# A change to a kernel

A Trainium2 kernel in raw Bass. Each change is traced through the code before it is run; then its result is given, and at the end why.

## The inputs

From the reference program:

~~~python
D_MODEL = 1024
BATCH = 1
SEQ = 256
DEPTH = 2
GRID_W = 64
Q_BLOCK = 128
EPS = 1e-6
MIN_FORGET = 1e-20
A_HEADS = 6
A_KV_HEADS = 2
A_GROUP = A_HEADS // A_KV_HEADS
A_HEAD_DIM = 64
A_AXIS_DIM = A_HEAD_DIM // 2
ROPE_THETA = 10000.0
A_WIDTH = A_HEADS * A_HEAD_DIM
A_KV_WIDTH = A_KV_HEADS * A_HEAD_DIM
B_HEADS = 4
B_HEAD_DIM = 48
B_V_DIM = 2 * B_HEAD_DIM
B_QK_WIDTH = B_HEADS * 2 * B_HEAD_DIM
B_WIDTH = B_HEADS * B_V_DIM
C_HEADS = 4
C_KEY_DIM = 64
C_VAL_DIM = 64
C_KEY_WIDTH = C_HEADS * C_KEY_DIM
C_VAL_WIDTH = C_HEADS * C_VAL_DIM
C_CHUNK = 16
D_MIX = A_WIDTH + B_WIDTH + C_VAL_WIDTH
IN_SPLITS = (A_WIDTH, A_KV_WIDTH, A_KV_WIDTH,
             B_QK_WIDTH, B_QK_WIDTH, B_WIDTH,
             C_KEY_WIDTH, C_KEY_WIDTH, C_KEY_WIDTH, C_VAL_WIDTH, C_VAL_WIDTH)
IN_COLS = A_WIDTH + 2 * A_KV_WIDTH + 2 * B_QK_WIDTH + B_WIDTH + 3 * C_KEY_WIDTH + 2 * C_VAL_WIDTH
D_FF = 2816
CONV_W = 3
MIX_WIDTH = D_MODEL
GROUP_WIDTH = MIX_WIDTH // 4
MIX_HEAD_DIM = 64
def setup_inputs(seed=0):
    out = dict(first_inputs(seed))
    for name, value in second_inputs(seed + 1).items():
        if name != "x":
            out[name + "_2"] = value
    return out
def setup_inputs(seed=0):
    import zlib
    import numpy as np
    out = dict(_drawn_inputs(seed))
    spreads = {}
    factors = {'a_q_norm': 8.0,
     'a_k_norm': 8.0,
     'b_q_norm': 3.301,
     'b_k_norm': 3.329,
     'b_sub_norm': 3.078,
     'c_out_norm': 4.299,
     'conv_b': 2.855,
     'mla_q_norm_2': 8.0,
     'mla_kv_norm_2': 7.128,
     'cf_dw_b_2': 4.908,
     'cf_ln_g_2': 7.369,
     'cf_ln_b_2': 7.287,
     'swa_sinks_2': 8.0,
     'mix_norm_g_2': 5.044}
    for name, (base, spread) in spreads.items():
        noise = np.random.default_rng([zlib.crc32(name.encode()), seed]).standard_normal(out[name].shape)
        drawn = base * np.exp(spread * noise) if base else spread * noise
        out[name] = __import__('jax').numpy.asarray(drawn.astype(out[name].dtype))
    for name, factor in factors.items():
        out[name] = (out[name] * factor).astype(out[name].dtype)
    return out
~~~

## The kernel

This version passes the check below. Parts that the changes do not touch are left out, as marked.

~~~python
import math
from collections import Counter
from contextlib import ExitStack
import numpy as np
import concourse.bass as bass
from concourse import mybir
from concourse.alu_op_type import AluOpType as ALU
F32 = mybir.dt.float32
F32R = mybir.dt.float32r
I32 = mybir.dt.int32
U32 = mybir.dt.uint32
ACT = mybir.ActivationFunctionType
AX = mybir.AxisListType
P = 128
SEQ = 256
TT = SEQ // P
D = 1024
# ... lines 18 to 24 left out
A_HEADS, A_KV, A_DIM = 6, 2, 64
B_HEADS, B_DIM = 4, 48
B_V = 2 * B_DIM
# ... lines 28 to 37 stand in the diff
COL_ORDER = (2, 3, 4, 5, 0, 1)
ROW2 = [(768, 416), (1696, 512)]
# ... lines 40 to 43 left out
M_QK = M_NOPE + M_ROPE
CF_K = 31
S_HEADS, S_KV, S_DIM, WINDOW = 4, 2, 64, 128
PH, NK, TOPK = 8, 128, 16
LEVELS = [1, 2, 4, 8, 16, 32, 64]
SLOTS = 4
class Chain:
    def __init__(self, sem):
        self.sem, self.n = sem, 0
    def link(self, eng, ins):
        self.mark(ins)
        self.settle(eng)
    def mark(self, ins):
        ins.then_inc(self.sem, 1)
        self.n += 1
    def settle(self, eng):
        eng.wait_ge(self.sem, self.n)
class Kernel:
    def __init__(self, nc, ctx, ins, out):
        self.nc, self.ctx, self.ins, self.out = nc, ctx, ins, out
# ... lines 64 to 72 left out
        self.ident = self.sb("ident", [P, P], F32)
# ... lines 74 to 96 left out
    def new_scope(self):
        self.stale += list(self.sems.values())
# ... lines 99 to 110 left out
        dst = self.raw[:, p % SLOTS, 0:2 * width]
# ... lines 112 to 169 left out
def bcast_mid(ap, n):
    v = ap.unsqueeze(len(ap.shape) - 1)
    return v.to_broadcast([*ap.shape[:-1], n, ap.shape[-1]])
def bcast_last(ap, n):
    return ap.unsqueeze(len(ap.shape)).to_broadcast([*ap.shape, n])
EARLY = 4
class TurnEntry:
    def __init__(self, K, name, src, gain, ps, add=None):
        self.K, self.src, self.gain, self.add = K, src, gain, add
        self.ps = ps.rearrange("p b (c s) -> p (b c) s", s=SEQ)
        self.k0 = K.half
        self.added, self.turned, self.hi_done, self.lo_done = (
            K.sem(f"{name}_{s}") for s in ("added", "turned", "hi_done", "lo_done"))
# ... lines 183 to 199 left out
        A, hi = self.K.nc.scalar, self.K.hT_hi
# ... lines 201 to 217 left out
        V, hi, lo = self.K.nc.vector, self.K.hT_hi, self.K.hT_lo
# ... lines 219 to 229 left out
    def __init__(self, K, ctx, name, gain, ps, junk, add=None):
# ... lines 231 to 234 left out
        self.squared, self.root, self.scaled = (K.sem(f"{name}_{s}") for s in ("squared", "root", "scaled"))
# ... lines 236 to 244 left out
        A = self.K.nc.scalar
# ... lines 246 to 259 left out
        K, V = self.K, self.K.nc.vector
# ... lines 261 to 274 left out
        self.bias = bias
# ... lines 276 to 282 left out
        self.mean_done, self.centre_done, self.root, self.scaled = (
            K.sem(f"{name}_{s}") for s in ("mean_done", "centre_done", "root", "scaled"))
# ... lines 285 to 294 left out
        A = self.K.nc.scalar
# ... lines 296 to 314 left out
        K, V = self.K, self.K.nc.vector
        link = lambda ins: K.dve.link(dve, ins)
# ... lines 317 to 344 left out
        K, V, x = self.K, self.K.nc.vector, self.src
# ... lines 346 to 357 left out
def project(K, name, blocks, rows_dst, tiles, cols_dst, entry, acc, col, after=(), also=None, beside=None,
# ... lines 359 to 363 left out
    row_free = [K.sem(f"{name}_row{t}_free") for t in range(TT)]
# ... lines 365 to 369 left out
    AHEAD = 2
# ... lines 371 to 578 left out
def attention(K, ctx, name, groups, probs, beside=None):
# ... lines 580 to 586 left out
    top = K.sb(f"{name}_max", [P, n, 2], F32, ctx)
    low = K.sb(f"{name}_neg_max", [P, n, 2], F32, ctx)
    snk = K.sb(f"{name}_sink_exp", [P, n, 2], F32, ctx)
    scores_done, max_done, exp_done, p_done, turn_done, turn_out, pv_done = (
        K.sem(f"{name}_{s}") for s in ("scores_done", "max_done", "exp_done", "p_done", "turn_done",
                                       "turn_out", "pv_done"))
    with nc.Block() as block:
        @block.tensor
        def _(pe):
            def scores(g):
                if g >= 3:
                    pe.wait_ge(exp_done, g - 2)
                for u in range(2):
                    ins = nc.tensor.matmul(s_ps[:, g % 3, u, :], groups[g]["q"][u], groups[g]["k"][u],
                                           start=True, stop=True)
                ins.then_inc(scores_done, 1)
            def turn(g):
                if groups[g]["mix"] is None:
                    pe.wait_ge(exp_done, g + 1)
                else:
                    pe.wait_ge(p_done, g + 1)
                if g >= 2:
                    pe.wait_ge(turn_out, g - 1)
                for u in range(1 if groups[g]["mix"] is not None else 2):
                    for c in range(TT):
                        ins = nc.tensor.transpose(t_ps[:, g % 2, u, c, :], p_sb[:, g % 3, u, c * P:(c + 1) * P],
                                                  K.ident[:])
                ins.then_inc(turn_done, 1)
            def values(g):
                pe.wait_ge(turn_out, g + 1)
                for u in range(1 if groups[g]["mix"] is not None else 2):
                    for c in range(TT):
                        ins = nc.tensor.matmul(groups[g]["out"][u], pt_sb[:, g % 2, u, c, :], groups[g]["v"][u](c),
                                               start=(c == 0), stop=(c == TT - 1))
                ins.then_inc(pv_done, 1)
# ... lines 622 to 644 left out
        def _(dve):
            def biggest(g, gr):
                dve.wait_ge(scores_done, g + 1)
                if gr["bias"] is None:
                    K.dve.link(dve, nc.vector.tensor_reduce(top[:, g, :], s_ps[:, g % 3], AX.X, ALU.max))
                    nc.vector.tensor_scalar(low[:, g, :], top[:, g, :], -gr["scale"], None,
                                            ALU.mult).then_inc(max_done, 1)
                    return
                if g >= 3:
                    dve.wait_ge(exp_done, g - 2)
                if len(gr["bias"].shape) == 2:
                    for u in range(2):
                        ins = nc.vector.scalar_tensor_tensor(s_sb[:, g % 3, u, :], s_ps[:, g % 3, u, :], gr["scale"],
                                                             gr["bias"], ALU.mult, ALU.add)
                else:
                    ins = nc.vector.scalar_tensor_tensor(s_sb[:, g % 3], s_ps[:, g % 3], gr["scale"],
                                                         gr["bias"], ALU.mult, ALU.add)
                K.dve.link(dve, ins)
                K.dve.link(dve, nc.vector.tensor_reduce(top[:, g, :], s_sb[:, g % 3], AX.X, ALU.max))
                if gr["sink"] is not None:
                    K.dve.link(dve, nc.vector.tensor_tensor(top[:, g, :], top[:, g, :], gr["sink"], ALU.max))
                nc.vector.tensor_scalar(low[:, g, :], top[:, g, :], -1.0, None, ALU.mult).then_inc(max_done, 1)
            def combine(g, gr):
                dve.wait_ge(exp_done, g + 1)
                if gr["sink"] is not None:
                    K.dve.link(dve, nc.vector.tensor_tensor(probs[:, g, :], probs[:, g, :], snk[:, g, :], ALU.add))
                ins = nc.vector.reciprocal(probs[:, g, :], probs[:, g, :])
                if gr["mix"] is None:
                    ins.then_inc(p_done, 1)
                    return
                K.dve.link(dve, ins)
                nc.vector.tensor_scalar(p_sb[:, g % 3, 0, :], p_sb[:, g % 3, 0, :], probs[:, g, 0:1], None, ALU.mult)
                K.dve.link(dve, nc.vector.tensor_tensor(probs[:, g, 1:2], probs[:, g, 1:2], gr["mix"], ALU.mult))
                nc.vector.scalar_tensor_tensor(p_sb[:, g % 3, 0, :], p_sb[:, g % 3, 1, :], probs[:, g, 1:2],
                                               p_sb[:, g % 3, 0, :], ALU.mult, ALU.add).then_inc(p_done, 1)
# ... lines 680 to 696 left out
def turn_heads(K, ctx, name, sources, dst):
    nc = K.nc
    ps = K.ps(f"{name}_ps", [P, 4, 2, SEQ], ctx)
    turned, out_even, out_odd = K.sem(f"{name}_turned"), K.sem(f"{name}_even_out"), K.sem(f"{name}_odd_out")
# ... lines 701 to 726 left out
def head_norm(K, ctx, name, jobs):
    nc = K.nc
    root, ready = K.sem(f"{name}_root_done"), K.sem(f"{name}_sums_done")
    heads = sum(j[3] for j in jobs)
    ms = K.sb(f"{name}_ms", [P, TT, heads], F32, ctx)
    rt = K.sb(f"{name}_rms", [P, TT, heads], F32, ctx)
    with nc.Block() as block:
        @block.vector
        def _(dve):
# ... lines 736 to 745 left out
            dve.wait_ge(root, len(jobs))
# ... lines 747 to 761 left out
        def _(act):
            h0 = 0
            for i, (src, dst, gain, h, w, eps, extra) in enumerate(jobs):
                act.wait_ge(ready, i + 1)
                nc.scalar.activation(rt[:, :, h0:h0 + h], ms[:, :, h0:h0 + h], ACT.Sqrt, scale=1.0 / w,
                                     bias=K.eps[:, 0:1] if eps == EPS1 else K.eps[:, 1:2]).then_inc(root, 1)
# ... lines 768 to 782 left out
def by_token(banks):
    return banks.rearrange("p (t h) n -> p t h n", h=2)
# ... lines 785 to 788 left out
    for b, (_, w) in enumerate(ROW1):
# ... lines 790 to 792 left out
class Beside:
# ... lines 794 to 799 left out
    def rest(self):
        while self.due is not None:
            self.due = next(self.steps, None)
def two_sides(bank, first, apart, m):
# ... lines 804 to 817 stand in the diff
        sb = lambda n, s, d=F32: K.sb(n, s, d, ctx)
        self.logits, self.out_gain, self.qk_gain = cols[:, 104:108], cols[:, 108:116], cols[:, 116:118]
        self.lconst, self.gains = sb("p1_consts", [P, 4]), sb("p1_rows", [P, I["rows1"].shape[1]])
        self.rows, self.chans = sb("row_products", [P, TT, ROW1_W]), sb("col_products", [P, COL1[1] // P, SEQ])
        self.cos_sin, self.alibi = sb("axial_cos_sin", [P, 2, TT, 256]), sb("alibi", [P, TT, B_HEADS, SEQ])
# ... lines 823 to 829 left out
        self.E, self.X = five(wide[:, 0:2048]), five(wide[:, 2048:4096])
        self.bT = wide[0:B_DIM, :].rearrange("p (h n) -> p h n", h=4 * B_HEADS)
        self.AT, self.across = sb("c_AT", [P, 2, 4, P]), sb("c_across", [P, 2, 4, P])
        self.oc, self.sg = sb("c_o", [P, TT, 256]), sb("c_silu_g", [P, TT, 256])
        self.qk = self.big.rearrange("p a h s -> p (a h s)").rearrange("p (t n) -> p t n", t=TT)
        self.rope = self.small.rearrange("p a h s -> p (a h s)").rearrange("p (x n w) -> p x n w", x=2, w=16)
        self.qkr, self.aT = sb("a_qk_turned", [P, TT, self.WA]), sb("a_T", [A_DIM, A_HEADS + A_KV, SEQ])
        self.bqk, self.ob = sb("b_qk", [P, TT, 2 * self.WB]), sb("b_out_rows", [P, TT, B_HEADS * B_V])
        self.lam = sb("b_lam", [P, 2 * B_DIM + 8])
        self.nlam = self.lam[:, 2 * B_DIM + 4:2 * B_DIM + 5]
        self.ms, self.rt = sb("mean_squares", [P, 4, TT, 16]), sb("root_mean_squares", [P, 4, TT, 16])
        self.p, self.pt = sb("att_exp", [P, 3, 2, SEQ]), sb("att_probs_T", [P, 2, 2, TT, P])
        self.top, self.low = sb("att_max", [P, 14, 2]), sb("att_neg_max", [P, 14, 2])
        self.sums, self.rec, self.ratio = sb("att_sums", [P, 14, 2]), sb("att_recip", [P, 14, 2]), sb("att_ratio", [P, 8, 1])
        self.mix = mix
        self.S = {n: K.sem(f"mid_{n}") for n in (
            "rows_in", "consts_in", "lb1", "lb2", "sig", "f", "ln", "key", "k0", "q", "x0", "logf", "lt_turned", "lt_out",
            "sums", "exp", "X", "prod", "placed", "zeros", "silu_g", "ms", "root", "dots", "exp_lam", "heads_ready",
            "s_in", "s_out", "max", "p_done", "t_in", "t_out", "pv", "o_done", "o_free", "mixed", "hi", "oc")}
        self.row_free, self.col_free, self.out_gains = K.sem("in1_row_free"), K.sem("in1_col_free"), K.sem("mid_out_gain")
# ... lines 850 to 857 left out
        self.s_bank = lambda job: left[:, job % 2].rearrange("p (u n) -> p u n", u=2)
        self.t_bank, self.o_bank = left[:, 2], left[:, 3]
# ... lines 860 to 887 left out
        K, I, l, S = self.K, self.I, self.l, self.S
# ... lines 889 to 891 left out
        for dst, src in ((self.gains[:], layer_vec(I["rows1"], l).partition_broadcast(P)),
                         (self.lconst[:], layer_vec(I["lconst"], l).partition_broadcast(P))):
# ... lines 894 to 903 left out
    def scalar(self, act):
        K, A, used = self.K, self.K.nc.scalar, self.K.sem("w_used")
# ... lines 906 to 932 left out
    def tensor(self, pe):
# ... lines 934 to 938 left out
        for v, k in enumerate(self.moments()):
# ... lines 940 to 950 left out
            elif k is not None:
# ... lines 952 to 955 left out
                if h == 0:
                    pe.wait_ge(self.S["t_out"], self.MIX_JOB[c] + 1)
# ... lines 958 to 962 left out
    def tensor_steps(self, pe):
        K, S, T, HT = self.K, self.S, self.K.nc.tensor, self.HT
        four = self.banks[:, 2:4].rearrange("p a (j n) -> p a j n", j=4)
        ident = K.ident[:]
# ... lines 967 to 983 left out
        def sums(i):
            m = self.LV[i]
            for hh in range(HT):
# ... lines 987 to 1001 left out
                ins.then_inc(S["sums"], 1)
# ... lines 1003 to 1010 left out
        for i in range(len(self.LV)):
            yield 21 + 2 * i
            pe.wait_ge(S["X"], i + 1)
# ... lines 1014 to 1016 left out
            product(lambda r, hh, cs: self.X[r, i % 2, hh, 1, cs], lambda r, hh, cs: self.X[r, i % 2, hh, 0, cs],
                    cross=(self.LV[i] == P))
            if i + 2 < len(self.LV):
                yield 22 + 2 * i
# ... lines 1021 to 1031 stand in the diff
        ins.then_inc(S["o_done"], 1)
        def turn_heads_job(job, src, d):
            if job >= 2:
                pe.wait_ge(S["s_out"], job - 1)
            else:
                pe.wait_ge(S["exp"], 2 * (len(self.LV) - 1))
            dst = self.s_bank(job)
            for u in range(2):
# ... lines 1040 to 1067 stand in the diff
                for c in range(TT):
                    ins = T.matmul(self.o_bank[:, c0:c0 + w], self.pt[:, g % 2, u, c, :], v(c),
                                   start=(c == 0), stop=(c == TT - 1))
# ... lines 1071 to 1138 stand in the diff
        yield 3
        act.wait_ge(S["lb1"], 1)
        A.activation(lb[:, 8:12], lb[:, 4:8], ACT.Exp).then_inc(S["lb2"], 1)
# ... lines 1142 to 1147 left out
        for x in (self.big, self.small):
            A.activation(flat(x), flat(x), ACT.Ln).then_inc(S["ln"], 1)
        yield 15
        act.wait_ge(self.col_free, 6)
        A.activation(self.q[:], self.chans[:, 0:HT, :], ACT.Silu).then_inc(S["q"], 1)
        act.wait_ge(S["key"], 1)
        for d in range(2):
            ins = A.activation(self.blk(self.X[:, 0, :, 1, :], 1, d), self.blk(self.key[:, d], 1, d), ACT.Copy)
        ins.then_inc(S["x0"], 1)
        yield 18
# ... lines 1158 to 1166 stand in the diff
                act.wait_ge(S["sums"], 2 * (i - 1) + hh + 1)
                if i >= 2:
                    act.wait_ge(S["X"], i - 1)
                A.activation(self.E[:, i % 2, hh].rearrange("p s n -> p (s n)"), self.banks[:, hh],
                             ACT.Exp).then_inc(S["exp"], 1)
            if i == 4:
# ... lines 1173 to 1186 stand in the diff
                ins = A.activation(dst, self.s_bank(job)[0:d], ACT.Copy)
            else:
                ins = A.activation(dst, self.s_bank(job)[0:d], ACT.Copy, scale=gain)
            ins.then_inc(S["s_out"], 1)
# ... lines 1191 to 1206 stand in the diff
            act.wait_ge(S["t_in"], job + 1)
            act.wait_ge(K.sem("w_used"), self.k0h + self.n_in)
            src = self.t_bank.rearrange("p (c n) -> p c n", c=2)
            for i, c in enumerate(chunks):
                gain = self.mix_gain(c)
                if gain is None:
# ... lines 1213 to 1249 stand in the diff
        return self.b_gain[:, c - 3:c - 2] if c < 6 else self.out_gain[:, c:c + 1]
    def vector_steps(self, dve):
        K, S, V, HT = self.K, self.S, self.K.nc.vector, self.HT
        mark, settle = K.dve.mark, lambda: K.dve.settle(dve)
        link = lambda ins: K.dve.link(dve, ins)
# ... lines 1255 to 1261 left out
        V.tensor_tensor(v3(pr), lg, bcast_last(mx[:, 0:HT], L), ALU.subtract).then_inc(S["lb1"], 1)
        V.tensor_scalar(self.b_gain[:], self.out_gain[:, 3:6], self.lconst[:, 1:2], None, ALU.mult).then_inc(self.out_gains, 1)
# ... lines 1264 to 1299 left out
        ins.then_inc(S["X"], 1)
# ... lines 1301 to 1311 left out
        def level(i):
# ... lines 1313 to 1319 left out
            V.tensor_tensor(self.X[:, i % 2, :, 0, :], self.E[:, i % 2, :, 0, :], self.q[:], ALU.mult).then_inc(S["X"], 1)
        def squares(src, dst, t):
            return V.tensor_tensor(dst[:, t], src[:, t], src[:, t], ALU.mult)
        def add_up(which, src, t, n):
            return V.tensor_reduce(self.ms[:, which, t, 0:n], src[:, t].rearrange("p (h w) -> p h w", h=n), AX.X, ALU.add)
        def mean(which, n, width):
            x = self.ms[:, which, :, 0:n]
            V.tensor_scalar(x, x, 1.0 / width, EPS1, ALU.mult, ALU.add).then_inc(S["ms"], 1)
        def inverse(which, n, count):
            dve.wait_ge(S["root"], count)
            link(V.reciprocal(self.ms[:, which, :, 0:n], self.rt[:, which, :, 0:n]))
        def scaled(src, dst, which, t, n):
            by = lambda x: x.rearrange("p (h w) -> p h w", h=n)
            return V.tensor_tensor(by(dst[:, t]), by(src[:, t]), bcast_last(self.ms[:, which, t, 0:n],
                                                                            src.shape[2] // n), ALU.mult)
        na = A_HEADS + A_KV
# ... lines 1336 to 1342 stand in the diff
            link(ins)
            yield
# ... lines 1345 to 1363 left out
            for x, y, op, o in ((0, 1, ALU.subtract, 0), (1, 0, ALU.add, 1)):
# ... lines 1365 to 1369 left out
                if o:
                    ins.then_inc(S["heads_ready"], 1)
# ... lines 1372 to 1374 left out
        norm = a_norm()
        yield 19
# ... lines 1377 to 1382 stand in the diff
        lam = self.lam
        dots, e = lam[:, 2 * B_DIM:2 * B_DIM + 2], lam[:, 2 * B_DIM + 2:2 * B_DIM + 4]
        prod = lam[:, 0:2 * B_DIM].rearrange("p (a d) -> p a d", a=2)
        lv = self.gains[:, -4 * B_DIM:].rearrange("p (a b d) -> p a b d", a=2, b=2)
# ... lines 1387 to 1469 stand in the diff
                gain = self.mix_gain(c)
                hi = K.hT_hi[:, c, :].bitcast(F32)
                if gain is None:
                    ins = V.tensor_tensor(K.hT_lo[:, c, :], src[:, i, :], hi, ALU.subtract)
                else:
# ... lines 1475 to 1518 stand in the diff
    up_src = lambda i, q: piece(I["w_up_c"], l, 2 * FT, i + FT * q)
    down_src = lambda i: piece(I["w_down"], l, FT, i)
    up_first = [(up_src(0, 0), 512), (up_src(0, 1), 512), (up_src(1, 0), 512), (up_src(1, 1), 512)]
    with ExitStack() as c1:
        mix = K.sb("mixed", [P, TT, D], F32, c1)
# ... lines 1524 to 1526 left out
    with ExitStack() as c1:
# ... lines 1528 to 1532 left out
        def conv(dve, up, b, i, done):
# ... lines 1534 to 1541 left out
            nc.vector.scalar_tensor_tensor(cv[:, b, 0:SEQ - 1], g[:, 1:SEQ], tap(2), cv[:, b, 0:SEQ - 1],
                                           ALU.mult, ALU.add).then_inc(done, 1)
# ... lines 1544 to 1567 left out
        link = lambda ins: self.K.dve.link(dve, ins)
        V, ang, k, r, inv, pos = self.K.nc.vector, self.ang, self.k, self.r, self.inv, self.pos
# ... lines 1570 to 1590 left out
def layer_norm(K, name, src, dst, gain, bias, width):
# ... lines 1592 to 1594 left out
    with ExitStack() as ctx:
        stats = K.sb(f"{name}_stats", [P, TT, n, 6], F32, ctx)
        mv = K.sb(f"{name}_mean_var", [P, TT, 2], F32, ctx)
        rt = K.sb(f"{name}_std", [P, TT], F32, ctx)
        ready, root = K.sem(f"{name}_var_done"), K.sem(f"{name}_std_done")
# ... lines 1600 to 1643 left out
        V, chans = self.K.nc.vector, self.chans
# ... lines 1645 to 1655 left out
        s, u, y, V = self.taken, self.u, self.y, self.K.nc.vector
# ... lines 1657 to 1672 left out
        turned, done = K.sem("conv_turned"), K.sem("conv_done")
# ... lines 1674 to 1699 left out
def mixer_attention(K, rows, gains, table, mix, mb, wb, w_uq, w_ukv, beside, biases_in):
    nc = K.nc
    SW = M_QR + M_KVR + M_ROPE
# ... lines 1703 to 1772 left out
        sums = K.sb("m_sums", [P, TT * n_heads // 2, 2], F32, ctx)
# ... lines 1774 to 1811 left out
def tile_of(buf, i, part=slice(None)):
# ... lines 1813 to 1829 left out
        self.K, self.shelf, self.src, self.next = K, shelf, src, next_pieces
        self.k0, self.name, self.which = K.half, name, half
# ... lines 1832 to 1894 left out
        self.K, self.shelf, self.gates, self.src, self.acc, self.next = K, shelf, gates, src, acc, next_pieces
# ... lines 1896 to 2043 left out
def choose_experts(K, qT, keys, iota16, chosen, phase):
    nc = K.nc
    HP = 2 * PH
    NEG_MAX = -3.0e38
    HK = PH * TOPK
    V = nc.vector
# ... lines 2050 to 2052 left out
        top = sb("top_scores", [P, TT, HP, TOPK])
# ... lines 2054 to 2057 left out
        part = sb("best_part", [P, TT, 2, HK], U32)
# ... lines 2059 to 2086 left out
        def link(dve, ins):
            ins.then_inc(K.dve.sem, 1)
            K.dve.n += 1
            fill(dve)
            dve.wait_ge(K.dve.sem, K.dve.n)
# ... lines 2092 to 2274 left out
def finish(K, acc, gain, bias, rows_in):
# ... lines 2276 to 2278 left out
    mean_done, centre_done, root, ready = (K.sem(f"last_{s}") for s in ("mean_done", "centre_done", "root", "ready"))
    with ExitStack() as ctx:
# ... lines 2281 to 2284 left out
        with nc.Block() as block:
# ... lines 2286 to 2291 left out
            def _(act):
                for t in range(TT):
                    act.wait_ge(mean_done, t + 1)
                    nc.scalar.activation(mv[:, t, 2:3], mv[:, t, 1:2], ACT.Sqrt, bias=K.eps[:, 1:2]).then_inc(root, 1)
                    nc.scalar.activation(centred[:, t, :], x[:, t, :], ACT.Identity,
                                         bias=minus[:, t:t + 1]).then_inc(centre_done, 1)
            @block.vector
            def _(dve):
# ... lines 2300 to 2309 left out
                for t in range(TT):
                    dve.wait_ge(root, t + 1)
# ... lines 2312 to 2314 left out
                    V.tensor_tensor(x[:, t], x[:, t], bias, ALU.add).then_inc(ready, 1)
        left = [s for s in list(K.sems.values()) + K.stale + list(K.core.values()) if s is not stored]
# ... lines 2317 to 2325 left out
def constants():
# ... lines 2327 to 2334 left out
    alibi = -slopes[:, None, None] * dist
    def by_token(x):
        return np.ascontiguousarray(x.reshape(-1, TT, P, SEQ).transpose(2, 1, 0, 3))
# ... lines 2338 to 2341 left out
    before, after = s <= t, s >= t
    sums = []
# ... lines 2344 to 2357 left out
    return {
        "causal": by_token(causal)[:, :, 0],
        "window": by_token(window),
        "iota": np.broadcast_to(np.arange(NK, dtype=f), (P, NK)),
# ... lines 2362 to 2368 stand in the diff
    }
# ... lines 2370 to 2414 left out
def build(nc, ins, out):
    with ExitStack() as ctx:
# ... lines 2417 to 2423 left out
        first = K.sem("first_in")
# ... lines 2425 to 2459 left out
    arrays, ins = {}, {}
    for name, a in laid.items():
        arrays[f"in_{name}"] = np.ascontiguousarray(a)
        ins[name] = nc.dram_tensor(f"in_{name}", a.shape, mybir.dt.from_np(a.dtype), kind="ExternalInput").ap()
# ... lines 2464 to 2467 left out
~~~

## The check

Each version is built for the chip and then run in the instruction-level simulator with its race detector on. The run must end, and the outputs must be finite and agree with the reference within bounds. A version can fail by a data race, a semaphore race, a deadlock, NaN or inf, wrong values, a read of memory that it has not written, or a refusal by the build. The simulator fills memory that was never written with NaN and refuses most reads of bytes that still belong to an earlier tile. The race detector takes semaphore waits and drains, with what follows from them, as order. Queue order serves between TensorE's matmuls and transposes, except in the row-tile case below; on another engine it does not order a compute instruction's write after an earlier compute instruction's read, whatever the distance. It also counts as data races, when nothing orders them, two engines on one PSUM bank and 32-partition quadrant, reads included; two matmuls from different row tiles of one tiling mode into one bank and quadrant; and two Pool instructions in which different Q7 cores both read or both write the same 16 partitions, the cores being counted from each operand's start partition. A wait on an engine's compute instruction covers its earlier compute instructions. Most reads of SBUF or PSUM bytes last written under another tensor's name are refused, padding included.

## Change 1, to the kernel above

~~~diff
--- before.py
+++ after.py
@@ -28,10 +28,11 @@
 C_HEADS, C_DIM = 4, 64
 D_FF = 2816
 FT = D_FF // P
-ROW1 = [(2560, 512), (0, 512), (512, 512), (1024, 512), (1536, 256)]
+ROW1 = [(0, 512), (2560, 512), (512, 512), (1024, 512), (1536, 256)]
 ROW1_W = sum(w for _, w in ROW1)
-A_QK0 = 512
-A_V0 = A_QK0 + (A_HEADS + A_KV) * A_DIM
+A_QK0 = 0
+C_V0 = A_QK0 + (A_HEADS + A_KV) * A_DIM
+A_V0 = C_V0 + 2 * C_HEADS * C_DIM
 B_QK0 = A_V0 + A_KV * A_DIM
 B_V0 = B_QK0 + 4 * B_HEADS * B_DIM
 COL1 = (1792, 768)
@@ -804,14 +805,15 @@
     return bass.AP(bank.tensor, bank.offset + first, [bank.ap[0], [apart, 2], [2 * m, P // (2 * m)], [1, m]])
 class FirstMiddle:
     AHEAD = 2
-    PAUSES = {52: 4, 62: 3}
+    PAUSES = {52: 2, 56: 10}
     WA = (A_HEADS + A_KV) * A_DIM
     WB = B_HEADS * B_DIM * 2
     HT = C_HEADS * C_DIM // P
     LV = LEVELS + [P]
-    OUT_ORDER = (6, 7, 0, 1, 2, 3, 4, 5)
-    TURN_A, ATT_A, TURN_B, ATT_B = 0, 4, 10, 18
-    MIX_JOB = {6: 6, 7: 6, 0: 7, 1: 7, 2: 8, 3: 17, 4: 17, 5: 18}
+    OUT_ORDER = (6, 7, 3, 4, 5, 0, 1, 2)
+    TURN_B, ATT_B, TURN_A, ATT_A = 0, 8, 16, 20
+    MIX_JOB = {6: 0, 7: 0, 3: 12, 4: 12, 5: 13, 0: 17, 1: 18, 2: 19}
+    TURN_JOB = (1, 2, 3, 4, 5, 6, 7, 8, 9, 10, 11, 14, 15, 16)
     def __init__(self, K, ctx, l, cols, entry, mix, after):
         self.K, self.l, self.entry, self.after, self.I = K, l, entry, after, K.ins
         I, HT = K.ins, self.HT
@@ -1021,11 +1023,11 @@
                 sums(i + 2)
         yield 38
         pe.wait_ge(S["placed"], len(self.LV) + 1)
-        pe.wait_ge(self.row_free, 2)
+        pe.wait_ge(self.row_free, 4)
         o = self.o_bank.rearrange("p (t n) -> p t n", t=TT)
         for t in range(TT):
             for h in range(C_HEADS):
-                v = lambda c: self.rows[:, c, h * C_DIM:(h + 1) * C_DIM]
+                v = lambda c: self.rows[:, c, C_V0 + h * C_DIM:C_V0 + (h + 1) * C_DIM]
                 dst = o[:, t, h * C_DIM:(h + 1) * C_DIM]
                 T.matmul(dst, self.AT[:, h % 2, 2 * t + h // 2, :], v(t), start=True, stop=False)
                 ins = T.matmul(dst, self.across[:, h % 2, 2 * (1 - t) + h // 2, :], v(1 - t), start=False, stop=True)
@@ -1040,28 +1042,26 @@
                 for t in range(TT):
                     ins = T.transpose(dst[0:d, u, t * P:(t + 1) * P], src(u, t), ident)
             ins.then_inc(S["s_in"], 1)
-        def scores(job, q, k, bias):
+        def scores(job, q, k):
             pe.wait_ge(S["s_out"], job - 1)
             dst = self.s_bank(job)
             for u in range(2):
-                ins = T.matmul(dst[:, u, :], q(u), k(u), start=True, stop=(bias is None))
-                if bias is not None:
-                    ins = T.matmul(dst[:, u, :], ident, bias, start=False, stop=True)
+                ins = T.matmul(dst[:, u, :], q(u), k(u), start=True, stop=True)
             ins.then_inc(S["s_in"], 1)
-        def turn(g, job, units):
+        def turn(g):
+            units = 1 if g < 8 else 2
             if units == 1:
-                pe.wait_ge(S["p_done"], g - 6 + 1)
+                pe.wait_ge(S["p_done"], g + 1)
             else:
-                pe.wait_ge(S["s_out"], self.ATT_A + g + 1)
-            if job:
-                pe.wait_ge(S["t_out"], job)
+                pe.wait_ge(S["s_out"], self.ATT_A + g - 8 + 1)
+            pe.wait_ge(S["t_out"], self.TURN_JOB[g])
             dst = self.t_bank.rearrange("p (u c n) -> p u c n", u=2, c=TT)
             for u in range(units):
                 for c in range(TT):
                     ins = T.transpose(dst[:, u, c, :], self.p[:, g % 3, u, c * P:(c + 1) * P], ident)
             ins.then_inc(S["t_in"], 1)
-        def values(g, job, epoch, first, parts):
-            pe.wait_ge(S["t_out"], job + 1)
+        def values(g, epoch, first, parts):
+            pe.wait_ge(S["t_out"], self.TURN_JOB[g] + 1)
             if first:
                 pe.wait_ge(S["o_free"], epoch)
             for u, (c0, w, v) in enumerate(parts):
@@ -1071,68 +1071,70 @@
             ins.then_inc(S["pv"], 1)
         def mix_job(job, chunks, ready):
             pe.wait_ge(*ready)
-            pe.wait_ge(S["t_out"], job)
+            if job:
+                pe.wait_ge(S["t_out"], job)
             dst = self.t_bank.rearrange("p (c n) -> p c n", c=2)
             for i, c in enumerate(chunks):
                 for t in range(TT):
                     ins = T.transpose(dst[:, i, t * P:(t + 1) * P], self.mix[:, t, c * P:(c + 1) * P], ident)
             ins.then_inc(S["t_in"], 1)
-        def a_scores(g):
-            t, h = g // 3, 2 * (g % 3)
-            scores(self.ATT_A + g, lambda u: self.aT[:, h + u, t * P:(t + 1) * P],
-                   lambda u: self.aT[:, A_HEADS + (h + u) // (A_HEADS // A_KV), :], None)
-        def a_values(g):
-            h = 2 * (g % 3)
-            part = lambda i: (i * A_DIM, A_DIM, lambda c: self.rows[:, c, A_V0 + (i // (A_HEADS // A_KV)) * A_DIM:
-                                                                    A_V0 + (i // (A_HEADS // A_KV) + 1) * A_DIM])
-            values(g, g, 1 + g // 3, g % 3 == 0, [part(h), part(h + 1)])
         def b_scores(g):
             t, h = g // 4, g % 4
             scores(self.ATT_B + g, lambda u: self.bT[:, 2 * h + u, t * P:(t + 1) * P],
-                   lambda u: self.bT[:, 2 * B_HEADS + 2 * h + u, :], self.alibi[:, t, h, :])
+                   lambda u: self.bT[:, 2 * B_HEADS + 2 * h + u, :])
         def b_values(g):
             h = g % 4
-            values(6 + g, 9 + g, 3 + g // 4, h == 0,
+            values(g, 1 + g // 4, h == 0,
                    [(h * B_V, B_V, lambda c: self.rows[:, c, B_V0 + h * B_V:B_V0 + (h + 1) * B_V])])
-        for j in range(4):
-            yield 42 + j // 2
-            if j == 0:
-                pe.wait_ge(S["heads_ready"], 1)
-            turn_heads_job(j, lambda u, t: self.qkr[:, t, (2 * j + u) * A_DIM:(2 * j + u + 1) * A_DIM], A_DIM)
-        pe.wait_ge(self.row_free, 6)
-        for s in range(6 + 4):
-            yield 44 + s
-            if s == 0:
-                pe.wait_ge(S["s_out"], 4)
-            if s < 6:
-                a_scores(s)
-            if 2 <= s < 8:
-                turn(s - 2, s - 2, 2)
-            if s >= 4:
-                a_values(s - 4)
-            if s == 8:
-                mix_job(6, (6, 7), (S["mixed"], 1))
+        def a_scores(g):
+            t, h = g % 2, 2 * (g // 2)
+            scores(self.ATT_A + g, lambda u: self.aT[:, h + u, t * P:(t + 1) * P],
+                   lambda u: self.aT[:, A_HEADS + (h + u) // (A_HEADS // A_KV), :])
+        def a_values(g):
+            t, h = g % 2, 2 * (g // 2)
+            def part(u):
+                v0 = A_V0 + ((h + u) // (A_HEADS // A_KV)) * A_DIM
+                return (t * P + u * A_DIM, A_DIM, lambda c: self.rows[:, c, v0:v0 + A_DIM])
+            values(8 + g, 3 + g // 2, t == 0, [part(0), part(1)])
         for j in range(8):
-            yield 52 + j // 2
+            yield 49 + j // 2
             if j == 0:
                 pe.wait_ge(S["heads_ready"], 2)
             turn_heads_job(self.TURN_B + j, lambda u, t: self.bqk[:, t, (2 * j + u) * B_DIM:(2 * j + u + 1) * B_DIM], B_DIM)
-            if j == 3:
-                mix_job(7, (0, 1), (S["o_free"], 3))
-            if j == 5:
-                mix_job(8, (2,), (S["o_free"], 3))
+            if j == 4:
+                mix_job(0, (6, 7), (S["mixed"], 1))
         for s in range(8 + 4):
-            yield 56 + s
+            yield 53 + s
             if s == 0:
                 pe.wait_ge(S["s_out"], self.ATT_B)
             if s < 8:
                 b_scores(s)
+            else:
+                j = s - 8
+                turn_heads_job(self.TURN_A + j, lambda u, t: self.qkr[:, t, (2 * j + u) * A_DIM:(2 * j + u + 1) * A_DIM], A_DIM)
             if 2 <= s < 10:
-                turn(6 + s - 2, 9 + s - 2, 1)
+                turn(s - 2)
             if s >= 4:
                 b_values(s - 4)
-        mix_job(17, (3, 4), (S["mixed"], 3))
-        mix_job(18, (5,), (S["mixed"], 3))
+        for s in range(6 + 4):
+            yield 63 + s
+            if s == 0:
+                pe.wait_ge(S["s_out"], self.ATT_A)
+            if s < 6:
+                a_scores(s)
+            if s == 5:
+                mix_job(13, (5,), (S["mixed"], 3))
+            if 2 <= s < 8:
+                turn(8 + s - 2)
+            if s >= 4:
+                a_values(s - 4)
+            if s == 4:
+                mix_job(12, (3, 4), (S["mixed"], 3))
+            if s == 8:
+                mix_job(17, (0,), (S["o_free"], 4))
+        mix_job(18, (1,), (S["o_free"], 5))
+        yield 74
+        mix_job(19, (2,), (S["o_free"], 6))
     def scalar_steps(self, act):
         K, S, A, HT, lb = self.K, self.S, self.K.nc.scalar, self.HT, self.lb
         flat = lambda x: x.rearrange("p a h s -> p (a h s)")
@@ -1158,9 +1160,11 @@
         for d in range(2):
             act.wait_ge(S["lt_turned"], d + 1)
             A.activation(self.lt[:, d].rearrange("p h t n -> p (h t n)"), self.banks[:, 2 + d], ACT.Copy).then_inc(S["lt_out"], 1)
-        yield 20
-        act.wait_ge(self.row_free, 2)
-        A.activation(self.sg[:], self.rows[:, :, 256:512], ACT.Silu).then_inc(S["silu_g"], 1)
+        yield 21
+        def root(which, n, count):
+            act.wait_ge(S["ms"], count)
+            A.activation(self.rt[:, which, :, 0:n], self.ms[:, which, :, 0:n], ACT.Sqrt).then_inc(S["root"], 1)
+        root(0, A_HEADS + A_KV, 1)
         for i in range(1, len(self.LV)):
             yield 19 + 2 * i
             for hh in range(HT):
@@ -1173,14 +1177,16 @@
                 act.wait_ge(S["dots"], 1)
                 dots, e = (self.lam[:, 2 * B_DIM + 2 * j:2 * B_DIM + 2 * j + 2] for j in range(2))
                 A.activation(e, dots, ACT.Exp).then_inc(S["exp_lam"], 1)
-        yield 34
-        def root(which, n, count):
-            act.wait_ge(S["ms"], count)
-            A.activation(self.rt[:, which, :, 0:n], self.ms[:, which, :, 0:n], ACT.Sqrt).then_inc(S["root"], 1)
-        root(0, A_HEADS + A_KV, 1)
+        yield 36
+        act.wait_ge(self.row_free, 4)
+        A.activation(self.sg[:], self.rows[:, :, C_V0 + 256:C_V0 + 512], ACT.Silu).then_inc(S["silu_g"], 1)
         yield 39
         act.wait_ge(S["o_done"], 1)
         A.activation(self.oc[:].rearrange("p t n -> p (t n)"), self.o_bank[:], ACT.Copy).then_inc(S["o_free"], 1)
+        yield 42
+        root(2, C_HEADS, 2)
+        yield 47
+        root(1, 4 * B_HEADS, 3)
         def heads(job, dst, d, gain):
             act.wait_ge(S["s_in"], job + 1)
             if gain is None:
@@ -1191,16 +1197,16 @@
         def exps(g, job, scale):
             act.wait_ge(S["max"], g + 1)
             if g >= 3:
-                act.wait_ge(S["t_in"], g - 2 if g - 3 < 6 else g - 2 + 3)
+                act.wait_ge(S["t_in"], self.TURN_JOB[g - 3] + 1)
             for u in range(2):
                 ins = A.activation(self.p[:, g % 3, u, :], self.s_bank(job)[:, u, :], ACT.Exp, bias=self.low[:, g, u:u + 1],
                                    scale=scale, accum_out=self.sums[:, g, u:u + 1])
             ins.then_inc(S["s_out"], 1)
-        def turned(g, job, units):
-            act.wait_ge(S["t_in"], job + 1)
+        def turned(g):
+            act.wait_ge(S["t_in"], self.TURN_JOB[g] + 1)
             if g >= 2:
                 act.wait_ge(S["pv"], g - 1)
-            n = 256 * units
+            n = 256 if g < 8 else 512
             A.activation(self.pt[:, g % 2].rearrange("p u c n -> p (u c n)")[:, 0:n], self.t_bank[:, 0:n],
                          ACT.Copy).then_inc(S["t_out"], 1)
         def mix_hi(job, chunks):
@@ -1213,37 +1219,39 @@
                     A.activation(K.hT_hi[:, c, :], src[:, i, :], ACT.Copy).then_inc(S["hi"], 1)
                 else:
                     A.activation(K.hT_hi[:, c, :], src[:, i, :], ACT.Copy, scale=gain).then_inc(S["hi"], 1)
-        for j in range(4):
-            yield 42 + j // 2
-            heads(j, self.aT[:, 2 * j:2 * j + 2, :], A_DIM, None)
-        for s in range(6 + 2):
-            yield 45 + s
-            if s < 6:
-                exps(s, self.ATT_A + s, A_DIM ** -0.5)
-            if s >= 2:
-                turned(s - 2, s - 2, 2)
-            if s == 5:
-                root(1, 4 * B_HEADS, 2)
-                root(2, C_HEADS, 3)
-        mix_hi(6, (6, 7))
         act.wait_ge(S["prod"], 1 + len(self.LV))
         for j in range(8):
-            yield 52 + j // 2
+            yield 49 + j // 2
             heads(self.TURN_B + j, self.bT[:, 2 * j:2 * j + 2, :], B_DIM, self.qk_gain[0:B_DIM, j // 4:j // 4 + 1])
-            if j == 3:
-                mix_hi(7, (0, 1))
-            if j == 5:
-                mix_hi(8, (2,))
-        for s in range(8 + 2):
-            yield 57 + s
+        yield 52
+        act.wait_ge(self.out_gains, 1)
+        mix_hi(0, (6, 7))
+        for s in range(8 + 4):
+            yield 54 + s
             if s < 8:
-                exps(6 + s, self.ATT_B + s, B_DIM ** -0.5)
-            if s >= 2:
-                turned(6 + s - 2, 9 + s - 2, 1)
-        root(3, B_HEADS, 4)
-        act.wait_ge(self.out_gains, 1)
-        mix_hi(17, (3, 4))
-        mix_hi(18, (5,))
+                exps(s, self.ATT_B + s, 1.0)
+            else:
+                heads(self.TURN_A + s - 8, self.aT[:, 2 * (s - 8):2 * (s - 8) + 2, :], A_DIM, None)
+            if 2 <= s < 10:
+                turned(s - 2)
+        for s in range(6 + 2):
+            yield 64 + s
+            if s < 6:
+                exps(8 + s, self.ATT_A + s, A_DIM ** -0.5)
+            if s == 2:
+                root(3, B_HEADS, 4)
+            if s == 5:
+                mix_hi(13, (5,))
+            if 2 <= s < 8:
+                turned(8 + s - 2)
+            if s == 4:
+                mix_hi(12, (3, 4))
+        yield 72
+        mix_hi(17, (0,))
+        yield 73
+        mix_hi(18, (1,))
+        yield 75
+        mix_hi(19, (2,))
     def mix_gain(self, c):
         if c < 3:
             return None
@@ -1336,7 +1344,7 @@
         a_rows, b_rows = self.rows[:, :, A_QK0:A_QK0 + self.WA], self.rows[:, :, B_QK0:B_QK0 + 2 * self.WB]
         qk, qkr = self.qk, self.qkr
         def a_norm():
-            dve.wait_ge(self.row_free, 4)
+            dve.wait_ge(self.row_free, 2)
             dve.wait_ge(S["lt_turned"], 2)
             for t in range(TT):
                 ins = squares(a_rows, qk, t)
@@ -1377,6 +1385,10 @@
         dve.wait_ge(S["zeros"], 1)
         dve.wait_ge(S["consts_in"], 4 * 16)
         place(0)
+        yield 20
+        next(norm)
+        yield 21
+        next(norm)
         yield 22
         place(1)
         level(1)
@@ -1387,83 +1399,83 @@
         link(V.tensor_tensor(prod, lv[:, :, 0, :], lv[:, :, 1, :], ALU.mult))
         V.tensor_reduce(dots, prod, AX.X, ALU.add).then_inc(S["dots"], 1)
         for i in range(2, len(self.LV)):
+            yield 19 + 2 * i
+            next(norm, None)
             yield 20 + 2 * i
             level(i)
             place(i)
-            if i >= 5:
-                yield 21 + 2 * i
-                next(norm)
+        for _ in norm:
+            pass
         dve.wait_ge(S["exp_lam"], 1)
         link(V.tensor_tensor(self.nlam, e[:, 1:2], e[:, 0:1], ALU.subtract))
         link(V.tensor_tensor(self.nlam, self.nlam, self.lconst[:, 0:1], ALU.subtract))
         yield 36
         place(len(self.LV))
-        for v in (37, 38, 39, 40):
-            yield v
-            next(norm, None)
-        for _ in norm:
-            pass
-        def biggest(g, job, scale):
-            dve.wait_ge(S["s_in"], job + 1)
-            link(V.tensor_reduce(self.top[:, g, :], self.s_bank(job), AX.X, ALU.max))
-            V.tensor_scalar(self.low[:, g, :], self.top[:, g, :], -scale, None, ALU.mult).then_inc(S["max"], 1)
-        def a_out(t):
-            dve.wait_ge(S["pv"], 3 * t + 3)
-            r = self.rec[:, 3 * t:3 * t + 3, :].rearrange("p a b -> p (a b)")
-            by = lambda x: x.rearrange("p (h w) -> p h w", h=A_HEADS)
-            V.tensor_tensor(by(self.mix[:, t, 0:A_HEADS * A_DIM]), by(self.o_bank[:, 0:A_HEADS * A_DIM]),
-                            bcast_last(r, A_DIM), ALU.mult).then_inc(S["o_free"], 1)
         mix_b, mix_c = self.mix[:, :, A_HEADS * A_DIM:3 * 256], self.mix[:, :, 3 * 256:D]
         n_b = 4 * B_HEADS
-        def b_norm():
-            dve.wait_ge(self.row_free, 8)
-            for t in range(TT):
-                ins = squares(b_rows, self.bqk, t)
-                mark(ins)
-                yield
-            settle()
-            for t in range(TT):
-                ins = add_up(1, self.bqk, t, n_b)
-                mark(ins)
-                yield
-            settle()
-            mean(1, n_b, B_DIM)
-            for t in range(TT):
-                ins = squares(self.oc, mix_c, t)
-            link(ins)
-            for t in range(TT):
-                ins = add_up(2, mix_c, t, C_HEADS)
-            link(ins)
-            mean(2, C_HEADS, C_DIM)
-            yield
-        norm = b_norm()
-        for s in range(6):
-            yield 44 + s
-            biggest(s, self.ATT_A + s, A_DIM ** -0.5)
-            if s >= 1:
-                dve.wait_ge(S["s_out"], self.ATT_A + s)
-                mark(V.reciprocal(self.rec[:, s - 1, :], self.sums[:, s - 1, :]))
-            if s == 0:
-                dve.wait_ge(S["o_free"], 1)
-            next(norm, None)
-        for _ in norm:
-            pass
-        dve.wait_ge(S["s_out"], self.ATT_A + 6)
-        link(V.reciprocal(self.rec[:, 5, :], self.sums[:, 5, :]))
-        a_out(0)
-        yield 50
-        inverse(2, C_HEADS, 3)
+        yield 40
+        dve.wait_ge(S["o_free"], 1)
+        for t in range(TT):
+            ins = squares(self.oc, mix_c, t)
+        link(ins)
+        for t in range(TT):
+            ins = add_up(2, mix_c, t, C_HEADS)
+        link(ins)
+        mean(2, C_HEADS, C_DIM)
+        yield 43
+        inverse(2, C_HEADS, 2)
         for t in range(TT):
             ins = scaled(self.oc, mix_c, 2, t, C_HEADS)
         link(ins)
         dve.wait_ge(S["silu_g"], 1)
         V.tensor_tensor(mix_c, mix_c, self.sg[:], ALU.mult).then_inc(S["mixed"], 1)
-        yield 51
-        inverse(1, n_b, 2)
+        dve.wait_ge(self.row_free, 8)
+        for t in range(TT):
+            yield 44 + t
+            mark(squares(b_rows, self.bqk, t))
+        settle()
+        for t in range(TT):
+            yield 45 + t
+            mark(add_up(1, self.bqk, t, n_b))
+        settle()
+        mean(1, n_b, B_DIM)
+        yield 48
+        inverse(1, n_b, 3)
         for t in range(TT):
             ins = scaled(b_rows, self.bqk, 1, t, n_b)
         ins.then_inc(S["heads_ready"], 1)
-        def mix_lo(job, chunks, done):
+        def biggest(g, job, scale, bias):
+            dve.wait_ge(S["s_in"], job + 1)
+            s = self.s_bank(job)
+            if bias is not None:
+                link(V.scalar_tensor_tensor(s, s, scale, bcast_mid(bias, 2), ALU.mult, ALU.add))
+            link(V.tensor_reduce(self.top[:, g, :], s, AX.X, ALU.max))
+            V.tensor_scalar(self.low[:, g, :], self.top[:, g, :], -scale if bias is None else -1.0, None,
+                            ALU.mult).then_inc(S["max"], 1)
+        def combine(g):
+            dve.wait_ge(S["s_out"], self.ATT_B + g + 1)
+            s, r = self.sums[:, g, :], self.rec[:, g, :]
+            link(V.reciprocal(r, s))
+            link(V.scalar_tensor_tensor(self.ratio[:, g, :], r[:, 1:2], self.nlam, s[:, 0:1], ALU.mult, ALU.mult))
+            p = self.p[:, g % 3]
+            V.scalar_tensor_tensor(p[:, 0, :], p[:, 1, :], self.ratio[:, g, :], p[:, 0, :],
+                                   ALU.mult, ALU.add).then_inc(S["p_done"], 1)
+        def b_out(t):
+            dve.wait_ge(S["pv"], 4 * t + 4)
+            r = self.rec[:, 4 * t:4 * t + 4, 0]
+            by = lambda x: x.rearrange("p (h w) -> p h w", h=B_HEADS)
+            V.tensor_tensor(by(self.ob[:, t]), by(self.o_bank[:, 0:B_HEADS * B_V]), bcast_last(r, B_V),
+                            ALU.mult).then_inc(S["o_free"], 1)
+            dve.wait_ge(S["o_free"], 2 + t)
+            link(squares(self.ob, mix_b, t))
+            link(add_up(3, mix_b, t, B_HEADS))
+        def a_out(p):
+            dve.wait_ge(S["pv"], 8 + 2 * p + 2)
+            by = lambda x: x.rearrange("p (t h w) -> p t h w", t=TT, h=2)
+            dst = self.mix[:, :, p * P:(p + 1) * P].rearrange("p t (h w) -> p t h w", h=2)
+            V.tensor_tensor(dst, by(self.o_bank[:, 0:TT * P]), bcast_last(self.rec[:, 8 + 2 * p:10 + 2 * p, :], A_DIM),
+                            ALU.mult).then_inc(S["o_free"], 1)
+        def mix_lo(chunks, done):
             src = self.t_bank.rearrange("p (c n) -> p c n", c=2)
             dve.wait_ge(S["hi"], done + len(chunks))
             for i, c in enumerate(chunks):
@@ -1475,44 +1487,45 @@
                     ins = V.scalar_tensor_tensor(K.hT_lo[:, c, :], src[:, i, :], gain, hi, ALU.mult, ALU.subtract)
             ins.then_inc(S["t_out"], 1)
         yield 52
-        mix_lo(6, (6, 7), 0)
-        a_out(1)
-        yield 54
-        mix_lo(7, (0, 1), 2)
-        mix_lo(8, (2,), 4)
-        def combine(g):
-            dve.wait_ge(S["s_out"], self.ATT_B + g + 1)
-            s, r = self.sums[:, 6 + g, :], self.rec[:, 6 + g, :]
-            link(V.reciprocal(r, s))
-            link(V.scalar_tensor_tensor(self.ratio[:, g, :], r[:, 1:2], self.nlam, s[:, 0:1], ALU.mult, ALU.mult))
-            p = self.p[:, g % 3]
-            V.scalar_tensor_tensor(p[:, 0, :], p[:, 1, :], self.ratio[:, g, :], p[:, 0, :],
-                                   ALU.mult, ALU.add).then_inc(S["p_done"], 1)
-        def b_out(t):
-            dve.wait_ge(S["pv"], 6 + 4 * t + 4)
-            r = self.rec[:, 6 + 4 * t:6 + 4 * t + 4, 0]
-            by = lambda x: x.rearrange("p (h w) -> p h w", h=B_HEADS)
-            V.tensor_tensor(by(self.ob[:, t]), by(self.o_bank[:, 0:B_HEADS * B_V]), bcast_last(r, B_V),
-                            ALU.mult).then_inc(S["o_free"], 1)
-            dve.wait_ge(S["o_free"], 4 + t)
-            link(squares(self.ob, mix_b, t))
-            link(add_up(3, mix_b, t, B_HEADS))
-        for s in range(8 + 4):
-            yield 56 + s
+        dve.wait_ge(self.out_gains, 1)
+        mix_lo((6, 7), 0)
+        for s in range(8 + 1):
+            yield 53 + s
             if s < 8:
-                biggest(6 + s, self.ATT_B + s, B_DIM ** -0.5)
-            if 1 <= s <= 8:
+                biggest(s, self.ATT_B + s, B_DIM ** -0.5, self.alibi[:, s // 4, s % 4, :])
+            if s >= 1:
                 combine(s - 1)
-            if s == 8:
-                b_out(0)
-        b_out(1)
-        mean(3, B_HEADS, B_V)
-        inverse(3, B_HEADS, 4)
-        for t in range(TT):
-            scaled(self.ob, mix_b, 3, t, B_HEADS).then_inc(S["mixed"], 1)
-        dve.wait_ge(self.out_gains, 1)
-        mix_lo(17, (3, 4), 5)
-        mix_lo(18, (5,), 7)
+        b_out(0)
+        for s in range(6 + 4):
+            yield 63 + s
+            if s < 6:
+                biggest(8 + s, self.ATT_A + s, A_DIM ** -0.5, None)
+            if 1 <= s < 7:
+                dve.wait_ge(S["s_out"], self.ATT_A + s)
+                mark(V.reciprocal(self.rec[:, 7 + s, :], self.sums[:, 7 + s, :]))
+            if s == 2:
+                b_out(1)
+                mean(3, B_HEADS, B_V)
+            if s == 3:
+                inverse(3, B_HEADS, 4)
+                for t in range(TT):
+                    scaled(self.ob, mix_b, 3, t, B_HEADS).then_inc(S["mixed"], 1)
+            if s == 4:
+                mix_lo((3, 4), 2)
+            if s == 5:
+                mix_lo((5,), 4)
+                settle()
+                a_out(0)
+            if s == 7:
+                settle()
+                a_out(1)
+            if s == 9:
+                a_out(2)
+        mix_lo((0,), 5)
+        yield 73
+        mix_lo((1,), 6)
+        yield 75
+        mix_lo((2,), 7)
 def first_layer(K, l, cols, after):
     nc, I = K.nc, K.ins
     K.new_scope()
@@ -2362,7 +2375,7 @@
         "inv_freq": (10000.0 ** (-np.arange(M_ROPE // 2, dtype=f) / (M_ROPE // 2))).astype(f),
         "ident": np.eye(P, dtype=f),
         "cos_sin": np.ascontiguousarray(table.transpose(2, 0, 1, 3)),
-        "alibi": by_token(alibi * f(B_DIM ** 0.5)),
+        "alibi": by_token(alibi),
         "sum_masks": np.concatenate(sums, 1).astype(f),
         "masks": np.ascontiguousarray(np.stack(masks, 1).astype(np.uint32)),
         "lconst": lconst,
~~~

### Trace

1. Hunks in diff order.
   - `ROW1` swaps its first two blocks; `A_QK0` moves, `C_V0` is new and `A_V0` is now taken from it.
   - `PAUSES`, `OUT_ORDER`, the job numbers, `MIX_JOB` and the new `TURN_JOB` change.
   - PE: the C values read `C_V0` behind `row_free` 4. The alibi matmul goes. B attention runs before A attention, and A is grouped by head pair.
   - ACT: `root(0)` moves to 21, the `sg` Silu to 36, and roots 2 and 1 swap counts.
   - DVE: `a_norm` starts at 20 behind `row_free` 2. Bias is added in PSUM by `biggest`. `a_out`, `b_out` and `mix_lo` are reordered, with new `o_free` and `hi` counts.
   - Host: alibi loses its factor sqrt(48).

2. Row columns. Source 0..511 is A q and k (384+128), now at rows 0..511. Source 2560..3071 is C v and g, now at 512..1023. `A_V0` = 0+512+512 = 1024, `B_QK0` = 1152, `B_V0` = 1920, ending at 2304 = `ROW1_W`. With two increments per block, A q/k needs `row_free` 2, C needs 4 and B q/k (1152..1919, blocks 2 and 3) needs 8. The waits are 2, 4 and 8, so they match.

3. Does the early `root(0)` deadlock? ACT at 21 waits for `ms` 1 before its first level exp. DVE's `level(1)` at 22 needs that exp. DVE calls `next(norm)` at 20 and 21, so the mean must come by the second call. The indentation of `link(ins)` and `yield` puts them after the loop over t, so the first call does both squares. The mean lies in omitted lines. In the passing code the calls were at 31, 33 and 35, with `root(0)` at 34; `add_up` and `mean` in the second call fit that. The third call at 23 can then wait for `root` 1, given at 21.

4. `qk` overlays `big` and is now written before levels 1 to 5. Are the old bytes still needed? The old code wrote it at 31, ahead of `level(6)` and `level(7)`, which use the same kinds of operands as the earlier levels. The turn of the logs is guarded by `dve.wait_ge(S["lt_turned"], 2)`, and DVE's own earlier reads are ordered through the PE turn that this wait sees.

5. Counts for the norms. DVE means are 0, 2, 1, 3, giving `ms` 1, 2, 3, 4. ACT roots are 0, 2, 1, 3 with waits 1, 2, 3, 4. Inverses wait for `root` 1, 2, 3, 4 in that order. These agree.

6. DVE waits for `row_free` 8 after `yield 43`, where the old code waited at 44. If the evacuation or a needed weight split came later on DVE itself, this would hang. Piece loops are in omitted lines. With 12 column pieces and 8 per row block, block 3 ends with piece 43. PE and ACT do not need DVE for this stretch in the printed steps: PE next waits on DVE at 49, and ACT at 47. This stays a risk; no printed line makes it a failure.

7. Score jobs: 0..7 turn B, 8..15 attend B, 16..19 turn A, 20..25 attend A. PE, ACT and DVE all follow this order. Job 16 waits for `s_out` 15, so job 14 has left bank 0. Job 25 waits for 24, so job 23 has left bank 1. DVE's in-place write to `s_bank` precedes `max`, then `exps`, then `s_out`, so it cannot meet the next PE write or ACT's read.

8. Is that in-place operation legal? Its input is PSUM fp32 `[P,2,256]`, its bias SBUF alibi viewed `[P,2,256]`, and its output fp32 PSUM. The Trainium skill allows VectorE one PSUM tensor input and 4-byte PSUM writes. Each output has its input's address. The value is qk/sqrt(48)+alibi, low is -max and exp scale is 1.0, the same math as before. The alibi load is among omitted lines; DVE has already waited for `consts_in` 4*16.

9. Turn jobs on PE: mix 0; turns 0..7 are 1..8; turns 8, 9, 10 are 9, 10, 11; mix 12; mix 13 at s=5 before turn 11 (14); turns 12 and 13 are 15 and 16; then 17, 18, 19. ACT has the same order: at s=4 `turned(10)` then mix 12, at s=5 mix 13 then `turned(11)`. Each PE job k waits for `t_out` k, so the alternate ACT and DVE increments are serialized. Job 0 skips the wait but waits for `mixed` 1, which follows `place(8)`, the last DVE read of the product banks.

10. `p` slots: `exps(3)` waits for `t_in` 2, from turn 0; `exps(8)` for 7, turn 5; `exps(13)` for 12, turn 10. Each reused slot was read out, and `combine` precedes its turn through `p_done`. `turned(g)` waits for `pv` g-1, so `pt[g%2]` is free.

11. `o_free`: oc gives 1, `b_out` 2 and 3, `a_out` 4, 5, 6. `b_values(0)` waits 1, `b_values(4)` 2, `a_values(0)` 3, `a_values(2)` 4 and `a_values(4)` 5. Could `b_values(4)` at s=8 block `b_out(0)`? `b_out(0)` needs `pv` 4 from s=7 and `exps(7)`, whose scores were issued at s=7. It proceeds.

12. A loop. DVE s=2: `b_out(1)` needs `pv` 8, issued before the A loop. ACT then gets `ms` 4, and DVE s=3 gives `mixed` 3. PE s=4 issues mix 12. At s=5, `mix_lo((5,),4)` needs `hi` 5 from ACT's mix 13; PE then passes turn 11 (`t_out` 14) and reaches `a_values(1)`, giving `pv` 10 for `a_out(0)`. At s=9, `a_out(2)` needs `pv` 14 from PE s=9, issued before mix 18. No cycle appears.

13. A output addressing: group 8+2p+t writes `o_bank` at t*128+u*64. `a_out(p)` reads (t,u,64) and `rec[8+2p..9+2p]`, in the same order. Group p is heads 2p and 2p+1, columns p*128..p*128+127 of mix, which is chunk p. Marked reciprocals 8 and 9 are settled at s=5; 12 and 13, marked at s=5 and 6, are settled at s=7 before `a_out(2)`.

14. Output moments. If `PAUSES` puts empty moments before a piece, pieces 52..55 (chunks 6, 7) fall at 54..57. Piece 56 (chunk 3) falls at 68, after mix 12 at 67. Chunk 5 at 72 follows mix 13 at 68, chunk 0 at 74 follows 17 at 71, chunk 1 at 76 follows 18 at 72, and chunk 2 at 78 follows 19 at 74. The old values give 56 and 69 by this reading, also consistent. `hi` bases 0, 2, 4, 5, 6, 7 match `OUT_ORDER`.

15. The removed `pe.wait_ge(self.row_free, 6)`: who orders A v and B v? A values run after `heads_ready` 2, which follows DVE's `row_free` 8 and so covers block 2. B v reaches block 4, with no printed wait in either version. By 57 PE has seen `t_out` from ACT and `p_done` from DVE, each issued beyond moment 52, and such a wait covers that engine's earlier work. Whichever engine copies rows out is therefore covered if its copy falls by then.

16. Forecast: pass. The riskiest new access is the in-place DVE bias on the score bank, closed by `act.wait_ge(S["max"], g + 1)` and PE's `s_out` wait. The residual doubts are a deadlock by the early `row_free` 8 or by `root(0)`, both resting on omitted lines.

Verdict before the run: it passes the check (chance of passing: 77 in 100).

### Result

The version passed the check. It also gave the right result on a Trainium2 chip.

## Why change 1 passed

A near version deadlocked:

~~~text
DeadlockException: Deadlock detected!
simulate(): machine quiescent with 15 timeline(s) still parked — deadlock:
  Core 0: PE waits for ACT, ACT waits for PE.
  The program has branches, so an instruction said to be still to come may never run.
  Core 0: PE is stuck at I-2009 (Matmult, kernel.py:1079): mid_t_out (Sem149) is 12 and must be >= 13. ACT I-587 (Activation, kernel.py:1209) would add 1, but comes 7 instructions after I-577, where ACT is stuck; 7 more instructions would add to it.
  Core 0: ACT is stuck at I-577 (EventSemaphore, just befor
~~~

From that version to this one:

~~~diff
--- before.py
+++ after.py
@@ -1123,4 +1123,6 @@
             if s < 6:
                 a_scores(s)
+            if s == 5:
+                mix_job(13, (5,), (S["mixed"], 3))
             if 2 <= s < 8:
                 turn(8 + s - 2)
@@ -1129,5 +1131,4 @@
             if s == 4:
                 mix_job(12, (3, 4), (S["mixed"], 3))
-                mix_job(13, (5,), (S["mixed"], 3))
             if s == 8:
                 mix_job(17, (0,), (S["o_free"], 4))
@@ -1240,9 +1241,10 @@
             if s == 2:
                 root(3, B_HEADS, 4)
+            if s == 5:
+                mix_hi(13, (5,))
             if 2 <= s < 8:
                 turned(8 + s - 2)
             if s == 4:
                 mix_hi(12, (3, 4))
-                mix_hi(13, (5,))
         yield 72
         mix_hi(17, (0,))
@@ -1509,6 +1511,7 @@
                 for t in range(TT):
                     scaled(self.ob, mix_b, 3, t, B_HEADS).then_inc(S["mixed"], 1)
+            if s == 4:
+                mix_lo((3, 4), 2)
             if s == 5:
-                mix_lo((3, 4), 2)
                 mix_lo((5,), 4)
                 settle()
~~~

The easiest place to break was the turn bank `t_bank`, shared by A's turns and by the mix turns of chunks 3, 4 and 5.

In the near version PE issued mix jobs 12 and 13 back to back at s = 4. Job 13 runs `pe.wait_ge(S["t_out"], job)`, so it needs 13. The message says `mid_t_out` "is 12 and must be >= 13". The missing increment is job 12's `mix_lo((3, 4), 2)`, which stood at DVE's s = 5 behind `biggest(8 + s, ...)`. That `biggest` waits for `s_in` 26, which comes from `a_scores(5)`, and PE issues it after mix 13.

The message prints only the PE and ACT pair. ACT I-577 is likely `mix_hi(13, (5,))` waiting for `t_in` 14. The part of DVE follows from the code. The count agrees: three `turned` calls and five `mix_lo` calls remain, eight additions, one named and "7 more".

In this version `mix_lo((3, 4), 2)` is at s = 4, where `biggest` needs only `a_scores(4)`, already issued before mix 12. PE and ACT take job 13 at s = 5, after `a_scores(5)` and `exps(13)`. The deciding rule is in the code: each engine meets its waits in program order, and an increment must not lie behind a wait on work that the blocked engine issues only later.

The trace in hindsight. The forecast was right. Steps 9 and 12 decided it: they order mix 12, mix 13 and turn 11 on PE and ACT and walk A's loop. Step 12 does not spell out that `mix_lo((3, 4), 2)` at s = 4 must precede the `biggest` of s = 5, which is what the near version lacked.

Steps 3, 4, 6, 8, 9, 14 and 15 rest partly on left-out lines; step 14 guesses how `PAUSES` works, and step 15 how the row copies are ordered.

The pass settles the doubts about a deadlock from `root(0)` and from the early `row_free` 8 in the simulator; the separate chip run gave the right result.

To carry over. When several engines serve one bank through numbered jobs, check for each job's wait that the increment before it is not placed behind another wait on work the blocked engine issues only later, loop trip by loop trip.
